# A change to a kernel

A Trainium2 kernel in raw Bass. Each change is traced through the code before it is run; then its result is given, and at the end why.

## The inputs

From the reference program:

~~~python
D_MODEL = 1024
BATCH = 1
SEQ = 2048
DEPTH = 2
GRID_W = 64
CTX_LEN = 256
D_MIX = 1024
FOUR_GROUPS = 4
FOUR_DIM = 64
D_FOUR = FOUR_GROUPS * FOUR_DIM
NA_HEADS = 6
NA_HEAD_DIM = 64
D_NA = NA_HEADS * NA_HEAD_DIM
NA_KH = 8
NA_KW = 16
GLA_HEADS = 4
GLA_DK = 48
GLA_DV = 96
D_GLA_K = GLA_HEADS * GLA_DK
D_GLA_V = GLA_HEADS * GLA_DV
GLA_RANK = 16
GLA_TAU = 16.0
GLA_CHUNK = 64
ROPE_BASE = 10000.0
EPS = 1e-6
IN_SIZES = (D_FOUR, D_FOUR, D_NA, D_NA, D_NA, D_NA, D_GLA_K, D_GLA_K, D_GLA_V, D_GLA_V, GLA_RANK, GLA_RANK)
D_IN = sum(IN_SIZES)
IN_SPLITS = tuple(int(s) for s in np.cumsum(IN_SIZES)[:-1])
_first_inputs = first_inputs
_narrow_inputs = first_inputs
DEPTH_2 = 1
N_HEADS = 8
HEAD_DIM = 64
ATTN_WIDTH = N_HEADS * HEAD_DIM
DILATIONS = ((128, 1), (512, 4), (2048, 16))
BLK = 128
ROPE_THETA = 10000.0
GMLP_GROUPS = 4
GMLP_WIDTH = D_MODEL // 2
GMLP_GROUP_DIM = GMLP_WIDTH // GMLP_GROUPS
CHUNK = 128
IN_COLS = 4 * ATTN_WIDTH + 3 * GMLP_WIDTH
def setup_inputs(seed=0):
    out = dict(first_inputs(seed))
    for name, value in second_inputs(seed + 1).items():
        if name != "x":
            out[name + "_2"] = value
    return out
def setup_inputs(seed=0):
    import zlib
    import numpy as np
    out = dict(_drawn_inputs(seed))
    spreads = {}
    factors = {'ctx': 3.016,
     'q_norm_2': 8.0,
     'k_norm_2': 8.0,
     'ln_v_g_2': 5.587,
     'ln_v_b_2': 6.109,
     'b_spatial_2': 2.918,
     'g_ple_2': 2.861,
     'b_ple_gate_2': 2.991}
    for name, (base, spread) in spreads.items():
        noise = np.random.default_rng([zlib.crc32(name.encode()), seed]).standard_normal(out[name].shape)
        drawn = base * np.exp(spread * noise) if base else spread * noise
        out[name] = __import__('jax').numpy.asarray(drawn.astype(out[name].dtype))
    for name, factor in factors.items():
        out[name] = (out[name] * factor).astype(out[name].dtype)
    return out
~~~

## The kernel

This version passes the check below. Parts that the changes do not touch are left out, as marked.

~~~python
import math
import numpy as np
import concourse.bass as bass
from concourse import mybir
from contextlib import contextmanager
F32 = mybir.dt.float32
F32R = mybir.dt.float32r
I32 = mybir.dt.int32
ALU = mybir.AluOpType
ACT = mybir.ActivationFunctionType
AX = mybir.AxisListType
D = 1024
# ... lines 13 to 71 left out
            self.stored.normed(sp, 2 * h)
            self.stored.normed(sp, 2 * h + 1)
        sp.dma_start(self.xb[h % 3], self.src(g).rearrange("(t p) d -> p t d", p=128)[:, t:t + 2, :]).then_inc(self.x_in[h % 3], 16)
    def squares(self, act, h, out):
        act.wait_ge(self.x_in[h % 3], 16 * (h // 3 + 1))
        for t in range(2):
            act.activation(out[:, :], self.xb[h % 3][:, t, :], ACT.Square, accum_out=self.ss[:, h % 2, t:t + 1])
            act.drain()
        act.activation(self.ss[:, h % 2, 2:4], self.ss[:, h % 2, 0:2], ACT.Sqrt, scale=1.0 / D, bias=self.eps[:, 0:1]).then_inc(self.ss_ok, 1)
    def norm(self, dve, h):
        nc, ss = self.nc, self.ss
        dve.wait_ge(self.ss_ok, h + 1)
        nc.vector.reciprocal(ss[:, h % 2, 2:4], ss[:, h % 2, 2:4])
        dve.drain()
        for t in range(2):
            last = nc.vector.tensor_scalar(self.xb[h % 3][:, t, :], self.xb[h % 3][:, t, :], ss[:, h % 2, 2 + t:3 + t], None, ALU.mult)
        last.then_inc(self.xn_ok, 1)
def ada_phase(nc, io, keep, tokens):
    with phase(nc, "ada") as P:
        cs = keep["cs"]
        wk = [P.sb(f"w{k}", [128, 2 * D]) for k in range(KC)]
        cw = P.sb("cw", [128, KC, 32])
        brow = P.sb("brow", [128, 512])
        arow = P.sb("arow", [128, 512])
        nw = P.sb("nw", [128, KC])
        acc = P.ps("acc")
        tp = P.ps("tp")
        sq = P.ps("sq", (128, 1024))
        w_in = [P.sem(f"w_in{k}") for k in range(KC)]
# ... lines 101 to 107 stand in the diff
                for k in range(KC):
                    sp.dma_start(wk[k][:, :], wv[0:1, k, :, 0:2 * D].rearrange("a p n -> p (a n)")).then_inc(w_in[k], 16)
                    if k in (4, 6):
                        tokens.load(sp, k // 2 - 2)
                sp.wait_ge(bz_ok, 1)
                for n in range(4):
                    for r in range(2):
                        sp.dma_start(brow[32 * n + r:32 * n + r + 1, :], io["b_ada"][0:1, n * 512:(n + 1) * 512]).then_inc(b_in, 16)
                sp.dma_start(nw[:, :], io["norm_wT"][0:1, :, :].rearrange("a p k -> p (a k)")).then_inc(b_in, 16)
            @block.gpsimd
            def _(pool):
                nc.gpsimd.memset(cw[:, :, :], 0.0).then_inc(z_ok, 1)
                nc.gpsimd.memset(brow[:, :], 0.0).then_inc(bz_ok, 1)
            @block.scalar
            def _(act):
                act.wait_ge(c_in, 16)
                act.activation(cs[:, :, :], cs[:, :, :], ACT.Silu)
                act.drain()
                act.wait_ge(z_ok, 1)
                act.activation(cw[:, :, 0:2], cs[:, :, :], ACT.Copy).then_inc(c_ok, 1)
                for h in range(2):
                    tokens.squares(act, h, sq)
            @block.tensor
            def _(pe):
                pe.wait_ge(c_ok, 1)
                for k in range(KC):
                    pe.wait_ge(w_in[k], 16)
                    for n in range(4):
                        last = nc.tensor.matmul(acc[32 * n:32 * n + 32, :], cw[:, k, :], wk[k][:, n * 512:(n + 1) * 512],
# ... lines 137 to 381 left out
            if kk == 2:
                pool.wait_ge(self.hi_dve, h + 1)
            else:
                pool.wait_ge(self.hi_act, 2 * h + kk // 2 + 1)
            k2 = slice(2 * kk, 2 * kk + 2)
            self.nc.gpsimd.tensor_tensor(self.hT.lo[:, k2, self.cols(h)], self.tm[0 if kk == 2 else 1 + kk // 2],
                                         self.hT.hi[:, k2, self.cols(h)].bitcast(F32), ALU.subtract).then_inc(self.lo_ok, 1)
    def done(self, eng):
        eng.wait_ge(self.tp_ok, 4 * self.NH)
        eng.wait_ge(self.lo_ok, 3 * self.NH)
def norm_project_cm(P, nc, tokens, hT, ident, scale_of, shift_of, normed, ahead, w, dst, ends, area, rotation, mod=None):
    NC, NH = len(ends), LT // 256
    pair = [(c, a, min(a + 512, ends[c])) for a in range(0, LT, 512) for c in (0, 1) if a < ends[c]]
    blocks = pair + [(c, a, min(a + 512, ends[c])) for c in range(2, NC) for a in range(0, ends[c], 512)]
    used = [[n for n, x in enumerate(blocks) if x[0] == c] for c in range(NC)]
    first, last_use = [u[0] for u in used], [u[-1] for u in used]
    reach = [max(x[2] for x in blocks[:n + 1]) // 256 for n in range(len(blocks))]
    tokens.xb.append(area[1][:, 0:2 * D].rearrange("p (t d) -> p t d", t=2))
    xb, x_in, xn_ok = tokens.xb, tokens.x_in, tokens.xn_ok
    tm = [area[1][:, 2 * D + 512 * j:2 * D + 512 * (j + 1)].rearrange("p (k t) -> p k t", k=2) for j in range(3)]
    raw = [P.sb(f"raw{j}", [128, KC, 128]) for j in range(2)]
    wb = [Split(P.sb, f"wb{j}", [128, KC, 128]) for j in range(2)]
    zo = [P.sb(f"zo{j}", [128, 512]) for j in range(4)]
    tp = [P.ps(f"ntp{b}") for b in range(2)]
    acc = [P.ps(f"acc{b}") for b in range(4)]
    w_in = [P.sem(f"w_in{j}") for j in range(2)]
    z_out = [P.sem(f"z_out{j}") for j in range(4)]
    tp_ok, tp_dve, tp_act = [P.sem(n) for n in ("tp_ok", "tp_dve", "tp_act")]
    first_ok, hi_dve, hi_act, lo_ok = [P.sem(n) for n in ("first_ok", "hi_dve", "hi_act", "lo_ok")]
# ... lines 411 to 417 stand in the diff
                if h >= 3:
                    sp.wait_ge(tp_ok, 4 * (h - 2))
                tokens.load(sp, h)
            def load(c):
                if c >= 2:
                    sp.wait_ge(w_ok, c - 1)
                sp.dma_start(raw[c % 2][:, :, :], w(c)).then_inc(w_in[c % 2], 16)
            if normed:
                rows(0)
                rows(1)
            load(0)
            rows(2)
            load(1)
            rows(3)
            def store(n):
                c, a, b = blocks[n]
                if n in rotation.at:
                    sp.wait_ge(rotation.rot_ok, rotation.at[n] + 1)
                else:
                    sp.wait_ge(ev_act if n % 2 else ev_dve, n // 2 + 1)
                sp.dma_start(dst(c, a, b), zo[n % 4][:, 0:b - a]).then_inc(z_out[n % 4], 16)
            for n, (c, a, b) in enumerate(blocks):
                if n + 4 < NH:
                    rows(n + 4)
                if n == 3:
                    load(2)
                elif n == first[c] and c >= 2 and c + 1 < NC:
                    load(c + 1)
                elif n == first[c] and c + 1 == NC:
# ... lines 447 to 655 left out
            act.wait_ge(self.b_out, 16 * u)
        act.activation(g, self.bank[u % 4][:, 0:w], ACT.Identity, bias=self.ba[:, 2 * d + hh:2 * d + hh + 1]).then_inc(self.g_ev, 1)
        act.drain()
        act.activation(s, g, ACT.Abs)
        act.drain()
        act.activation(s, s, ACT.Exp, scale=-1.0)
        act.drain()
        act.activation(s, s, ACT.Ln, bias=1.0).then_inc(self.ln_ok, 1)
    def dve(self, dve, u):
        hh, d, a, w = self.place(u)
        g, s, nc = self.g[:, 0:w], self.s[:, 0:w], self.nc
        dve.wait_ge(self.ln_ok, u + 1)
        nc.vector.scalar_tensor_tensor(s, g, 0.0, s, ALU.min, ALU.subtract)
        dve.drain()
        if d == 0:
            nc.vector.tensor_tensor_scan(g, self.start[:, 0:w], s, 0.0, ALU.mult, ALU.add).then_inc(self.b_ok, 1)
        else:
            nc.vector.tensor_tensor_scan(g[:, ::-1], self.start[:, 0:w], s[:, ::-1], 0.0, ALU.mult, ALU.add).then_inc(self.b_ok, 1)
    def finished(self, sp):
        sp.wait_ge(self.b_out, 16 * 20)
def project_tm(P, nc, hT, first, w, dst, widths, funcs, tiles, heads=None, spatial=None, decays=None, turn=None):
    n_chunks, width = len(funcs), max(widths)
    at = [sum(tiles[:c]) for c in range(n_chunks + 1)]
    raw, w_in = first.raw, first.w_in
    wb = Split(P.sb, "tw", [128, KC, width])
    zo = [P.sb(f"tz{j}", [128, width]) for j in range(3)]
    acc = [P.ps(f"tacc{b}") for b in range(3)]
    k_used = P.sem("k_used")
    hi_ok, lo_dve, lo_pool = P.sem("hi_ok"), P.sem("lo_dve"), P.sem("lo_pool")
# ... lines 685 to 691 stand in the diff
                turn.load(sp, 0)
                first.load(sp)
                turn.load(sp, 1)
                heads.load(sp)
            if decays:
                decays.load(sp)
            def load(c):
                sp.wait_ge(lo_dve, KC // 2 * c)
                sp.wait_ge(lo_pool, KC // 2 * c)
                sp.dma_start(raw[:, :, 0:widths[c]], w(c)).then_inc(w_in, 16)
            for c in range(n_chunks):
                if c + 1 < n_chunks:
                    load(c + 1)
                if turn and c == 1:
                    turn.done(sp)
                    spatial.load(sp)
                for t in range(tiles[c]):
                    n = at[c] + t
                    if turn and c == 0 and t % 2 == 0 and t // 2 + 2 < turn.NH:
                        turn.load(sp, t // 2 + 2)
                    if decays and n - 2 in decays.at:
                        decays.store(sp, decays.at[n - 2])
                    if n in units:
                        heads.finished(sp, units[n])
                    elif spatial and c == n_chunks - 1:
                        spatial.finished(sp, t)
                    else:
                        sp.wait_ge(ev, n + 1)
                    sp.dma_start(dst(c, t), zo[n % 3][:, 0:widths[c]]).then_inc(z_out[n % 3], 16)
# ... lines 721 to 927 left out
    def bias(self, nc, dve):
        nc.vector.memset(self.table[0][:, :, 512:512 + LC], 0.0)
        dve.wait_ge(self.lines_in, 16 * 6)
        dve.wait_ge(self.near_in, 16 * NA_H * QR)
        self.build(dve, 0)
def fourier_phase(nc, l, io, keep, na):
    with phase(nc, f"four{l}") as P:
        dch = P.sb("dch", [128, 2, 2, 256])
        wf = P.sb("wf", [128, 2, 256])
        w2 = P.sb("w2", [128, 2, 512])
        fx = P.sb("fx", [128, 2, LT])
        d1 = P.sb("d1", [128, N2, 3, 128])
        d2 = P.sb("d2", [128, 2, 128])
        dc = P.sb("dc", [128, 2, 2, 256])
        NAB = N2 if na.last else N2 + 2
        LF = LX if na.last else LT
        ab = P.sb("ab", [128, N2 + 2, 512])
        yo = [P.sb(f"yo{j}", [128, 512]) for j in range(4)]
        fo = P.sb("fo", [128, NX, 256])
        acc = [P.ps(f"acc{b}") for b in range(6)]
        fx_in, w_in, d1_in, d2_in, w2_mm, w2_ok, ab_mm, ab_dve, ab_act, y_mm, y_ev, o_mm, o_ev = [P.sem(s) for s in (
            "fx_in", "w_in", "d1_in", "d2_in", "w2_mm", "w2_ok", "ab_mm", "ab_dve", "ab_act", "y_mm", "y_ev",
            "o_mm", "o_ev")]
        y_out = [P.sem(f"y_out{j}") for j in range(4)]
        yi_in = [[P.sem(f"yi_in{h}{j}") for j in range(4)] for h in range(2)]
        NY = N2 // 2
        ystore = io["four_y"].rearrange("(h p u) c -> h p u c", h=2, u=NY)
        yload = io["four_y"].rearrange("(h r) (x c) -> h (r x) c", h=2, x=2)
# ... lines 956 to 962 stand in the diff
                sp.dma_start(wf[:, :, :], io["w_four"][l:l + 1, :, :, :].rearrange("a p k n -> p (a k) n")).then_inc(w_in, 16)
                sp.dma_start(fx[:, :, 0:LF], io["zcm"][0:2, :, 0:LF].rearrange("c p t -> p c t")).then_inc(fx_in, 16)
                sp.dma_start(d1[:, :, :, :], io["dft_1"]).then_inc(d1_in, 16)
                sp.dma_start(d2[:, :, :], io["dft_2"]).then_inc(d2_in, 16)
                sp.dma_start(dc[:, :, :, :], io["dft_ctx"]).then_inc(d2_in, 16)
                na.load_lines(sp, io)
                na.load_tokens(sp, io)
                def load_y(h):
                    sp.wait_ge(y_mm, NY * (h + 1))
                    for j in range(4):
                        sp.wait_ge(y_out[j], 32 * (h + 1))
                    for j in range(4):
                        sp.dma_start(ab[:, 4 * j:4 * j + 4, 256 * h:256 * h + 256],
                                     yload[h, j * 512:(j + 1) * 512, :].rearrange("(a p) c -> p a c", p=128)).then_inc(yi_in[h][j], 16)
                for i in range(2 * NY):
                    sp.wait_ge(y_ev, i + 1)
                    sp.dma_start(ystore[i // NY, :, i % NY, :], yo[i % 4][:, :]).then_inc(y_out[i % 4], 16)
                    if i == NY + 1:
                        load_y(0)
                load_y(1)
                for n in range(1, NX, 2):
                    sp.wait_ge(o_ev, first + 5 + n // 4)
                    sp.dma_start(mix[n, :, :, :], fo[:, n, :]).then_inc(na.four_sp, 16)
            @block.gpsimd
            def _(pool):
                na.clear(nc, pool)
                na.load_bias(pool, l, io)
                for r in range(QR):
# ... lines 991 to 1099 left out
def neighbourhood_phase(nc, l, io, keep, na, pre):
    with phase(nc, f"na{l}") as P:
# ... lines 1102 to 1108 left out
        pt = [P.sb(f"pt{j}", [128, 2, 6, 128]) for j in range(2)]
        ot = [P.sb(f"ot{j}", [128, 128]) for j in range(2)]
        st = P.sb("st", [128, 2, NA_H, 4])
        rd = P.sb("rd", [128, 2, NA_H])
        o = [P.sb(f"o{j}", [128, D_NA]) for j in range(2)]
        sp_ps = P.ps("sp", (128, 1536))
        tpa, tpb = [P.ps(f"tpa{j}") for j in range(2)], P.ps("tpb")
        ops, otp = P.ps("ops"), P.ps("otp")
        (vc_in, c_mm, s_mm, m_ok, e_ok, ta_mm, tb_mm, ta_ev, tb_ev, pv_mm, ot_ev, back_mm, o_ev) = [P.sem(s) for s in (
            "vc_in", "c_mm", "s_mm", "m_ok", "e_ok", "ta_mm", "tb_mm", "ta_ev", "tb_ev", "pv_mm", "ot_ev", "back_mm", "o_ev")]
        o_out = [P.sem(f"o_out{j}") for j in range(2)]
        v_in = [P.sem(f"v_in{j}") for j in range(2)]
        windows = na.windows
        NWIN = len(windows)
        tiles = windows + [None] * (0 if na.last else LC // 128)
        units = [(i, h) for i in range(len(tiles)) for h in range(NA_H)]
        NU = len(units)
        NP = NU // 2
        first = 4 * NA_H
        kind_of = [na.kinds.index(w.kind) for w in windows]
        first_tile = [kind_of.index(y) for y in range(len(na.kinds))]
        v_loaded = [sum(len(w.parts) for w in windows[i % 2:i + 1:2]) for i in range(NWIN)]
        def width(i):
            return tiles[i].width if tiles[i] else 0
        def key_tiles(i, h):
            out, c0 = [], LC if h % 2 else 0
            ctx = 0 if h % 2 else width(i)
            if tiles[i]:
                for j, (_, _, nk) in enumerate(tiles[i].chunks()):
# ... lines 1138 to 1144 stand in the diff
                    w = windows[i]
                    if i >= 2:
                        sp.wait_ge(pv_mm, NPT * (i - 1))
                    for j, (r, n, nk) in enumerate(w.chunks()):
                        src = io["ztm"][0:LX, 1024:1024 + D_NA].rearrange("(r c) d -> r c d", c=GRID)[r:r + n, w.m0:w.m0 + w.nc, :]
                        sp.dma_start(v[i % 2][0:nk, j, :], src).then_inc(v_in[i % 2], 16)
                load_v(0)
                sp.dma_start(vc[:, :, :], io["ztm"][LX:LT, 1024:1024 + D_NA].rearrange("(t p) c -> p t c", p=128)).then_inc(vc_in, 16)
                load_v(1)
                for i, w in enumerate(tiles):
                    if i == 2:
                        na.four_stored(sp)
                        pre.load(sp, io)
                    if i + 2 < NWIN:
                        load_v(i + 2)
                    sp.wait_ge(o_ev, i + 1)
                    dst = w.query_rows(io["mix"][:, 256:640]) if w else io["mix"][LX + (i - NWIN) * 128:LX + (i - NWIN + 1) * 128, 256:640]
                    sp.dma_start(dst, o[i % 2][:, :]).then_inc(o_out[i % 2], 16)
                for j in range(2):
                    sp.wait_ge(o_out[j], 16 * (len(tiles) // 2))
            @block.gpsimd
            def _(pool):
                def queries(i):
                    if i >= 3:
                        pool.wait_ge(s_mm, NPT * (i - 2))
                    na.queries(nc, i)
                nc.gpsimd.memset(na.table[1][:, :, 512:512 + LC], 0.0).then_inc(na.zero_ok, 1)
                for i in range(len(tiles)):
                    if i >= 1 and i + 2 < len(tiles):
# ... lines 1174 to 1336 left out
def gla_phase(nc, l, io, keep, wo, pre):
# ... lines 1338 to 1343 left out
    with phase(nc, f"gla{l}") as P:
        mask = P.sb("mask", [128, 2, CH], I32)
        twice, after, flat = P.sb("twice", [128, CH]), P.sb("after", [128, CH]), P.sb("flat", [128, 2, CH])
# ... lines 1347 to 1354 left out
        S = P.sb("S", [128, 2, NCH, GDV])
        NQ = LT // GDV
        S_rest = P.sb("S_rest", [128, LT])
        asum = [P.sb(f"asum{j}", [128, 2, CH]) for j in range(2)]
        o = [P.sb(f"o{j}", [128, 2 * GDV]) for j in range(4)]
        score = [P.ps(f"score{j}", (128, 2, 512)) for j in range(2)]
        bank = [score[n // 2][:, n % 2, :] for n in range(4)] + [P.ps(f"bank{n}") for n in range(4, 8)]
        aps = [[bank[2 * j + h] for h in range(2)] for j in range(2)]
        ops_of = lambda g: bank[6:8] if g >= NO + 3 and (g - NO) % 2 else bank[4:6]
        ups = [[[bank[b] for b in pair] for pair in ((6, 7), (0, 1), (2, 3), (4, 5), (6, 7), (6, 7), (6, 7))], [bank[6:8]] * 7]
        back_bank = lambda hh, j: bank[6 + j % 2 if hh else 4 + j % 4]
        UB = 5
        batches = [range(s0, min(s0 + UB, NCH - 1)) for s0 in range(0, NCH - 1, UB)]
        NB = len(batches)
        NS = NCH - 1
        tiles = linear_tiles(l)
        def steps_needed(n):
            return max(order[0].index(2 * n + 1), order[1].index(2 * n))
        QW, QB = LQ // 4, (3, 4)
        build = {5 + 2 * i: i for i in range(NB)}
        pieces = {3: (0, 1), 4: (2, 3), 5: (4, 5), 7: (6,), 9: (7,)}
        def state(hh, d, c):
            if hh == 0:
                return S[:, d, c, :]
            n = 2 * order[d].index(c) + d
            return (k, S_rest, q)[n // NQ][:, n % NQ * GDV:(n % NQ + 1) * GDV]
        names = ("cst_in",
                 "exp_q", "exp_k", "qd_ok", "kd_ok", "kte_ok", "kte_pool", "kt_mm", "kt_ev", "u_mm", "s_ok", "a_mm", "a_ok", "i_mm", "o_mm", "o_ok")
        m = {n: P.sem(n) for n in names}
        b_in = [P.sem(f"b{d}_in") for d in range(2)]
        q_in, k_in = P.sem("q_in"), P.sem("k_in")
        v_in = [P.sem(f"v_in{j}") for j in range(3)]
# ... lines 1387 to 1393 stand in the diff
                    t0, t1 = ((13, NT), (0, 3), (3, 13))[j]
                    sp.dma_start(v[:, t0:t1, :], io["ztm"][128 * t0:128 * t1, 1024 + D_NA:TM].rearrange("(t p) c -> p t c", p=128)).then_inc(v_in[j], 16)
                for cc in range(2):
                    sp.dma_start(mask[64 * cc:64 * cc + 64, :, :],
                                 io["gla_mask"][64 * cc:64 * cc + 64, :, 64 * cc:64 * cc + 64]).then_inc(m["cst_in"], 16)
                load_values(0)
                load_values(1)
                sp.dma_start(qd[1][0][:, :], decay_sums(io, 1, 0)).then_inc(b_in[0], 16)
                sp.dma_start(k[:, :], io["zcm"][11, :, :]).then_inc(k_in, 16)
                load_values(2)
                sp.dma_start(qd[1][1][:, :], decay_sums(io, 1, 1)).then_inc(b_in[1], 16)
                sp.dma_start(q[:, 0:LQ], io["zcm"][9, :, 0:LQ]).then_inc(q_in, 16)
                wo.load_norm(sp, l, io)
                for g in range(2 * NO):
                    hh, n = g // NO, tiles[g % NO]
                    if g == NO:
                        sp.wait_ge(m["o_ok"], NO)
                    if NO <= g < NO + KC:
                        wo.load_row(sp, l, io, g - NO)
                    if g == NO + 4:
                        sp.wait_ge(o_out[NO % 4], 16 * (NO // 4 + 1))
                        wo.load_first(sp, l, io)
                    sp.wait_ge(m["o_ok"], g + 1)
                    sp.dma_start(io["mix"][n * 128:(n + 1) * 128, 640 + hh * 192:640 + (hh + 1) * 192],
                                 o[g % 4][:, :]).then_inc(o_out[g % 4], 16)
                for j in range(4):
                    sp.wait_ge(o_out[j], 16 * (NO // 2))
            @block.tensor
            def _(pe):
# ... lines 1423 to 1744 left out
def out_phase(nc, l, io, keep, wo, stored):
    NO = NX if l == DEPTH - 1 else NT
    xin = lambda t: (io["xres"][t * 128:(t + 1) * 128, :] if l else
                     io["x"][t * 128:(t + 1) * 128, :] if t < NX else io["ctx"][(t - NX) * 128:(t - NX + 1) * 128, :])
    last_layer = l == DEPTH - 1
    NXB = len(stored.xo)
    LAG = 3 if last_layer else 2
    seq = output_tiles(l)
    with phase(nc, f"out{l}") as P:
        gate = P.sb("gate", [128, 2, D])
        gw = wo.gw
        mx = [wo.mx, P.sb("mx1", [128, D])]
        gt = [wo.gt, P.sb("gt1", [128, D])]
        x = [P.sb(f"x{j}", [128, D]) for j in range(NXB)]
        mT = [Split(P.sb, f"mT{j}", [128, KC, 128]) for j in range(2)]
        y = P.sb("y", [128, D])
        sq = P.sb("sq", [128, GH, GDV])
        ss = P.sb("ss", [128, 2, 2, GH])
        junk = P.sb("junk", [128, D])
        nb = P.sb("nb", [128, 2, 2])
        xn = [P.sb(f"xn{j}", [128, D]) for j in range(2)]
        sq_ok, rs_ok, xn_ok = [P.sem(n) for n in ("sq_ok", "rs_ok", "xn_ok")]
        xo, xno = stored.xo, stored.xno
        if last_layer:
            wrow = P.sb("wrow", [128, D])
            ns = P.sb("ns", [128, 2, 2])
        tp = [[P.ps(f"tp{j}{h}") for h in range(2)] for j in range(2)]
        acc = [[P.ps(f"acc{j}{h}") for h in range(2)] for j in range(2)]
        gate_in, ss_ok, sr_ok, m_ok, t_mm, t_dve, t_act, y_mm, y_ok, x_ok = [P.sem(s) for s in (
            "gate_in", "ss_ok", "sr_ok", "m_ok", "t_mm", "t_dve", "t_act", "y_mm", "y_ok", "x_ok")]
# ... lines 1775 to 1781 stand in the diff
                    rows = slice(seq[t] * 128, (seq[t] + 1) * 128)
                    if t >= 2:
                        sp.wait_ge(m_ok, t - 1)
                        sp.wait_ge(t_mm, t - 1)
                    if t >= 1:
                        sp.dma_start(mx[t % 2][:, :], io["mix"][rows, :]).then_inc(ld[t % 2], 16)
                        sp.dma_start(gt[t % 2][:, :], io["ztm"][rows, 0:D]).then_inc(ld[t % 2], 16)
                    if t >= NXB:
                        sp.wait_ge(xo[t % NXB], 16 * (t // NXB))
                        sp.wait_ge(xn_ok, t - NXB + 1)
                    sp.dma_start(x[t % NXB][:, :], xin(seq[t])).then_inc(xl[t % NXB], 16)
                    if t == 1:
                        for s in range(2):
                            sp.dma_start(gate[:, s, :], bcast_rows(gate_rows(io, l)[s, :], D)).then_inc(gate_in, 16)
                        if last_layer:
                            sp.dma_start(wrow[:, :], bcast_rows(io["norm_f"], D)).then_inc(wrow_in, 16)
                sp.wait_ge(xn_ok, NO)
                sp.dma_start(normed_rows(io, seq[NO - 1]), xn[(NO - 1) % 2][:, :]).then_inc(stored.last, 16)
            @block.gpsimd
            def _(pool):
                def store_normed(t):
                    pool.wait_ge(xn_ok, t + 1)
                    pool.dma_start(normed_rows(io, seq[t]), xn[t % 2][:, :]).then_inc(xno[t % 2], 16)
                for t in range(NO):
                    pool.wait_ge(x_ok, t + 1)
                    pool.dma_start(io["xres"][seq[t] * 128:(seq[t] + 1) * 128, :], x[t % NXB][:, :]).then_inc(xo[t % NXB], 16)
                    if t >= 2:
                        store_normed(t - 2)
# ... lines 1810 to 2129 left out
def branch_phase(nc, io, keep, fw):
# ... lines 2131 to 2142 left out
    with phase(nc, "br") as P:
# ... lines 2144 to 2154 left out
        S = [[P.ps(f"S{h}{j}") for j in range(2)] for h in range(2)]
        T = [P.ps(f"T{a}") for a in range(2)]
        O, OT = P.ps("O"), P.ps("OT")
        (band_in, s_mm, m_ok, e_ok, x_mm, x_ev, pv_mm, ot_ev, back_mm, o_ev) = [P.sem(n) for n in (
            "band_in", "s_mm", "m_ok", "e_ok", "x_mm", "x_ev", "pv_mm", "ot_ev", "back_mm", "o_ev")]
        t_mm = [P.sem(f"t_mm{a}") for a in range(2)]
        t_ev = [P.sem(f"t_ev{a}") for a in range(2)]
        ld = [P.sem(f"ld{j}") for j in range(5)]
        lv = [P.sem(f"lv{j}") for j in range(5)]
        out = [P.sem(f"out{j}") for j in range(6)]
        def rows(n):
            br, r, c, b = blocks[n]
            return io["branch"][br].rearrange("(n r) c -> r n c", r=r)[c, b * 128:(b + 1) * 128, :]
        def value_rows(n):
            br, r, c, b = blocks[n]
            w = 8 * r
            return io["z2"].rearrange("(m i r) c -> r i m c", r=r, i=16 // r)[c, :, b * w:(b + 1) * w, D:D + 512]
        def halves(n):
            return (0, 1) if blocks[n][3] else (1,)
        def slots(s):
            n, pairs = steps[s]
            return [(p, w) for p in pairs for w in halves(n)]
        def spans(s):
            n, pairs = steps[s]
            w = 128 * len(halves(n))
            return [(p, w * j // 256, w * j % 256, w) for j, p in enumerate(pairs)]
        def queries(h, p, n):
            _, r, c, b = blocks[n]
            return qT[64 * h:64 * h + 64, p, c + r * 128 * b:c + r * (128 * (b + 1) - 1) + 1:r]
        def keys(h, p, n, b0):
# ... lines 2185 to 2191 stand in the diff
                def load_x(t):
                    if t >= 5:
                        sp.wait_ge(x_mm, 2 * t - 8)
                    sp.dma_start(x[t % 5][:, :], io["z2"][t * 128:(t + 1) * 128, 0:D]).then_inc(ld[t % 5], 16)
                def load_v(n):
                    if n >= 5:
                        sp.wait_ge(pv_mm, ends[n - 4] + 1)
                    sp.dma_start(vp[n % 5][:, :], value_rows(n)).then_inc(lv[n % 5], 16)
                for n in range(2):
                    load_x(n)
                load_v(0)
                for n in range(2, 5):
                    load_x(n)
                for n in range(1, 3):
                    load_v(n)
                for n in range(NB):
                    if n + 5 < NX:
                        load_x(n + 5)
                    if n + 3 < NB:
                        load_v(n + 3)
                    if n % 4 == 2 and n // 4 < KC:
                        fw.load(sp, io, raw, n // 4)
                    if n == NB - 8:
                        fw.load_spatial(sp, io)
                    sp.wait_ge(o_ev, n + 1)
                    sp.dma_start(rows(n), o[n % 6][:, :]).then_inc(out[n % 6], 16)
                for j in range(6):
                    sp.wait_ge(out[j], 16 * (NB // 6))
            @block.tensor
# ... lines 2221 to 2362 left out
                for s in range(NS + 2):
                    if s + AHEAD < NU:
                        taken(s + AHEAD)
                    if s + 1 < NS:
                        exps(s + 1)
                    if 1 <= s <= NS:
                        values_out(s - 1)
                    if s - 2 in ends:
                        n = steps[s - 2][0]
                        act.wait_ge(back_mm, s - 1)
                        act.activation(o[n % 6][:, 0:512], O[:, :], ACT.Copy).then_inc(o_ev, 1)
def mixed_phase(nc, io, keep, fw):
    with phase(nc, "mo") as P:
        wo = fw.wo
        ws, tril, bs, cst_in, sto = fw.ws, fw.tril, fw.bs, fw.spatial_in, fw.sto
        wsT = P.sb("wsT", [128, 4, 128])
        ob = [P.sb(f"ob{j}", [128, 3, ORW]) for j in range(3)]
        z = [P.sb(f"z{j}", [128, 4, 512]) for j in range(3)]
        h = [P.sb(f"h{j}", [128, D]) for j in range(3)]
        mx = [P.sb(f"mx{j}", [128, D]) for j in range(2)]
        mT = [Split(P.sb, f"mT{j}", [128, KC, 128]) for j in range(2)]
        sm = P.sb("sm", [128, 8, 3, HB])
        junk = P.sb("junk", [128, D])
        accO = [[P.ps(f"accO{j}{i}") for i in range(2)] for j in range(2)]
        TD, TE, SG = P.ps("TD"), P.ps("TE"), P.ps("SG")
        (wsT_mm, wsT_ok, ed_ok, ex_ok, sg_mm, sg_ev, mx_ok, t_mm, hi_act, t_ev, o_mm, h_ok, sq_ok) = [P.sem(n) for n in (
            "wsT_mm", "wsT_ok", "ed_ok", "ex_ok", "sg_mm", "sg_ev", "mx_ok", "t_mm", "hi_act", "t_ev", "o_mm", "h_ok", "sq_ok")]
        ldz = [P.sem(f"ldz{j}") for j in range(3)]
        ldo = [P.sem(f"ldo{j}") for j in range(3)]
# ... lines 2392 to 2398 stand in the diff
                    if t >= 3:
                        sp.wait_ge(mx_ok, t - 2)
                    sp.dma_start(z[t % 3][:, :, :].rearrange("p a b -> p (a b)"), io["z2"][rows(t), 1536:WB]).then_inc(ldz[t % 3], 16)
                    sp.dma_start(ob[t % 3][:, :, :], io["branch"][:, rows(t), :].rearrange("b p c -> p b c")).then_inc(ldo[t % 3], 16)
                load(0)
                load(1)
                for t in range(NX):
                    if t + 2 < NX:
                        load(t + 2)
                    if 3 <= t < KC + 5:
                        fw.load_gate(sp, io, t - 3)
            @block.gpsimd
            def _(pool):
                def load_h(t):
                    if t >= 3:
                        pool.wait_ge(sto[t % 3], 16 * (t // 3))
                    pool.dma_start(h[t % 3][:, :], io["xres"][rows(t), :]).then_inc(ldh[t % 3], 16)
                for t in range(3):
                    load_h(t)
                for t in range(NX):
                    pool.wait_ge(h_ok, t + 1)
                    pool.wait_ge(sq_ok, t + 1)
                    pool.dma_start(io["xres"][rows(t), :], h[t % 3][:, :]).then_inc(sto[t % 3], 16)
                    if 1 <= t and t + 2 < NX:
                        load_h(t + 2)
            @block.tensor
            def _(pe):
                def spatial(t):
                    pe.wait_ge(ldz[t % 3], 16 * (t // 3 + 1))
# ... lines 2428 to 2553 left out
                for t in range(NX):
                    if t + 1 < NX:
                        take(t + 1)
                    if t + 2 < NX:
                        weights(t + 2)
                    if t >= 1:
                        square(t - 1)
                square(NX - 1)
def last_phase(nc, io, keep, fw):
    with phase(nc, "fin") as P:
        gp = P.sb("gp", [128, KC])
        bg = P.sb("bg", [128, D])
        h = [P.sb(f"h{j}", [128, D]) for j in range(4)]
        hn = [P.sb(f"hn{j}", [128, D]) for j in range(2)]
        hT = [Split(P.sb, f"hT{j}", [128, KC, 128]) for j in range(2)]
        pl = [P.sb(f"pl{j}", [128, 256]) for j in range(2)]
        plT = [Split(P.sb, f"plT{j}", [128, 2, 128]) for j in range(2)]
        sg = [P.sb(f"sg{j}", [128, D]) for j in range(2)]
        wl = P.sb("wl", [128, 4, D], F32R)
        accG = [P.ps(f"accG{i}") for i in range(2)]
        accP = [P.ps(f"accP{i}") for i in range(2)]
        TD, TE, TP = P.ps("TD"), P.ps("TE"), P.ps("TP")
        hi = lambda k: fw.wo.hi[:, k, :] if k < KC else fw.wo.lo[:, k - KC, :]
        lo = lambda k: fw.wo.lo[:, k + 2, :] if k < KC - 2 else wl[:, k - KC + 2, :]
        (cst_in, rs_ok, r_ok, w_hi, w_dve, w_pool, hn_ok, t_mm, p_mm, hi_act, t_ev, g_mm, pl_mm, gb_ok, sg_ok, out_ok) = [P.sem(n) for n in (
            "cst_in", "rs_ok", "r_ok", "w_hi", "w_dve", "w_pool", "hn_ok", "t_mm", "p_mm", "hi_act", "t_ev", "g_mm", "pl_mm",
            "gb_ok", "sg_ok", "out_ok")]
        ldh = [P.sem(f"ldh{j}") for j in range(4)]
        ldp = [P.sem(f"ldp{j}") for j in range(2)]
# ... lines 2583 to 2589 stand in the diff
                    if t >= 4:
                        sp.wait_ge(out[t % 4], 16 * (t // 4))
                    fw.stored(sp, t)
                    sp.dma_start(h[t % 4][:, :], io["xres"][rows(t), :]).then_inc(ldh[t % 4], 16)
                    if t >= 2:
                        sp.wait_ge(p_mm, t - 1)
                    sp.dma_start(pl[t % 2][:, :], io["p2"][rows(t), :]).then_inc(ldp[t % 2], 16)
                for t in range(NX):
                    load(t)
                    if t == 0:
                        sp.dma_start(gp[:, :], io["g_ple_T"]).then_inc(cst_in, 16)
                        sp.dma_start(bg[:, :], bcast_rows(io["b_ple_gate"], D)).then_inc(cst_in, 16)
            @block.gpsimd
            def _(pool):
                for k in range(1, KC + 2, 2):
                    pool.wait_ge(w_hi, k + 1)
                    nc.gpsimd.tensor_tensor(lo(k), fw.rows[:, k, :], hi(k).bitcast(F32), ALU.subtract).then_inc(w_pool, 1)
                for t in range(NX):
                    pool.wait_ge(out_ok, t + 1)
                    pool.dma_start(io["out"][0, rows(t), :], h[t % 4][:, :]).then_inc(out[t % 4], 16)
                for j in range(4):
                    pool.wait_ge(out[j], 16 * (NX // 4))
            @block.tensor
            def _(pe):
                def spread(t):
                    pe.wait_ge(ldp[t % 2], 16 * (t // 2 + 1))
                    if t >= 1:
                        pe.wait_ge(t_ev, t)
                    for k in range(2):
# ... lines 2619 to 2767 left out
                                lambda k, g: keep["scale"][:, k, g // 4:g // 4 + 1],
                                lambda k, g: keep["shift"][:, k, g // 4:g // 4 + 1], l > 0, first.load,
                                lambda c: io["w_cm"][l * CM + order[c], :, :, :], lambda c, a, b: io["zcm"][order[c], :, a:b], ends, [area, late],
                                Rotation(P, nc, io, area, (2, 3, 4, 5)), None if last else Modulation(P, nc, io, keep, late))
            with phase(nc, f"tm{l}") as P:
                tiles = [NX if last else NT] * 2 + [NT] * 2
                project_tm(P, nc, hT, first, lambda c: io["w_gate" if c < 2 else "w_val"][l * 2 + c % 2, :, :, :],
                           lambda c, t: io["ztm"][t * 128:(t + 1) * 128, (c * 512 if c < 2 else 256 + c * 384):(c * 512 + 512 if c < 2 else 640 + c * 384)],
                           [512, 512, 384, 384], [ACT.Silu] * 2 + [ACT.Copy] * 2, tiles, decays=DecaySums(P, nc, l, io, tiles))
    with phase(nc, f"pre{l}") as Q:
        pre = LinearInputs(Q, nc)
        with phase(nc, f"nain{l}") as P:
            na = Neighbourhood(P, last)
            fourier_phase(nc, l, io, keep, na)
            pre.place(P, LX if last else LT)
            neighbourhood_phase(nc, l, io, keep, na, pre)
        with phase(nc, f"wo{l}") as P:
            wo = OutputWeights(P, nc, l, pre)
            gla_phase(nc, l, io, keep, wo, pre)
            out_phase(nc, l, io, keep, wo, stored)
def program(nc, io):
    keep = {
        "ident": nc.alloc_sbuf_tensor("ident", [128, 128], F32),
        "eps": nc.alloc_sbuf_tensor("eps", [128, 1], F32),
        "cs": nc.alloc_sbuf_tensor("cs", [128, KC, 2], F32),
        "shift": nc.alloc_sbuf_tensor("shift", [128, KC, 2], F32),
        "scale": nc.alloc_sbuf_tensor("scale", [128, KC, 2], F32),
        "g_in": nc.alloc_sbuf_tensor("g_in", [128, KC], F32),
# ... lines 2796 to 2802 stand in the diff
                sp.dma_start(keep["g_in"][:, :], io["g_in_T"]).then_inc(g_in, 16)
                sp.wait_ge(ident_in, 16)
                sp.wait_ge(g_in, 16)
            @block.vector
            def _(dve):
                nc.vector.memset(keep["eps"][:, :], EPS).then_inc(eps_ok, 1)
                dve.wait_ge(eps_ok, 1)
    stored = None
    for l in range(DEPTH):
        before, stored = stored, TokenStores(nc, l, 7 if l == DEPTH - 1 else 5)
        first_layer(nc, l, io, keep, before, stored)
    second_block(nc, io, keep, stored)
def laid_out(a):
    f = lambda n: np.ascontiguousarray(a[n])
    sizes = (256, 256, 384, 384, 384, 384, 192, 192, 384, 384, 16, 16)
    at = np.cumsum((0,) + sizes)
    w = f("w_in")
    fx, fg, nq, nk, nv, ng, gq, gk, gv, gg, zf, zb = (w[:, :, at[i]:at[i + 1]] for i in range(12))
    def heads_padded(t, n=GH):
        out = np.zeros(t.shape[:-1] + (n, 64), t.dtype)
        out[..., :GDK] = t.reshape(t.shape[:-1] + (n, GDK))
        return out.reshape(t.shape[:-1] + (n * 64,))
    gqz = heads_padded(gq)
    gqz[..., GDK:64], gqz[..., 64 + GDK:128] = zf, zb
    cm = np.concatenate([fx, nq, nk, gqz, heads_padded(gk)], -1)
    def chunks(t, m):
        L = t.shape[0]
        return np.ascontiguousarray(t.reshape(L, KC, 128, -1, m).transpose(0, 3, 2, 1, 4).reshape(-1, 128, KC, m))
# ... lines 2831 to 2921 left out
~~~

## The check

Each version is built for the chip and then run in the instruction-level simulator with its race detector on. The run must end, and the outputs must be finite and agree with the reference within bounds. A version can fail by a data race, a semaphore race, a deadlock, NaN or inf, wrong values, a read of memory that it has not written, or a refusal by the build. The simulator fills memory that was never written with NaN and refuses most reads of bytes that still belong to an earlier tile.

## Change 1, to the kernel above

~~~diff
--- before.py
+++ after.py
@@ -101,7 +101,7 @@
         c_in, b_in, z_ok, bz_ok, c_ok, rows_ok, cols_ok, mm_ok = [P.sem(s) for s in (
             "c_in", "b_in", "z_ok", "bz_ok", "c_ok", "rows_ok", "cols_ok", "mm_ok")]
         wv = io["w_ada"].rearrange("l (k p) n -> l k p n", p=128)
-        with nc.Block() as block:
+        with nc.Block(no_gpsimd_drain=True) as block:
             @block.sync
             def _(sp):
                 sp.dma_start(cs[:, :, :], io["cT"]).then_inc(c_in, 16)
@@ -411,7 +411,7 @@
     mm_ok, ev_dve, ev_act, w_ok = [P.sem(s) for s in ("mm_ok", "ev_dve", "ev_act", "w_ok")]
     rotation.plan(blocks, tp)
     cols = lambda h: slice(256 * h, 256 * (h + 1))
-    with nc.Block() as block:
+    with nc.Block(no_gpsimd_drain=True) as block:
         @block.sync
         def _(sp):
             def rows(h):
@@ -685,7 +685,7 @@
     z_out = [P.sem(f"tz_out{j}") for j in range(3)]
     units = {n: u for u, n in enumerate(at[c] + t for c in range(n_chunks) if funcs[c] is None for t in range(tiles[c]))}
     mm_ok, ev = [P.sem(s) for s in ("tmm_ok", "tev")]
-    with nc.Block() as block:
+    with nc.Block(no_gpsimd_drain=True) as block:
         @block.sync
         def _(sp):
             if turn:
@@ -956,7 +956,7 @@
         first = 0 if na.last else 1
         NO = first + 8
         mix = io["mix"][0:LX, 0:256].rearrange("(a b c) d -> b a c d", a=16, b=16)
-        with nc.Block() as block:
+        with nc.Block(no_gpsimd_drain=True) as block:
             @block.sync
             def _(sp):
                 sp.dma_start(dch[:, :, :, :], io["dft_ch"]).then_inc(w_in, 16)
@@ -1138,7 +1138,7 @@
                     out.append((0, j, nk, c0))
                     c0 += nk
             return out + [(1, j, 128, ctx + j * 128) for j in range(LC // 128)]
-        with nc.Block() as block:
+        with nc.Block(no_gpsimd_drain=True) as block:
             @block.sync
             def _(sp):
                 def load_v(i):
@@ -1387,7 +1387,7 @@
         o_out = [P.sem(f"o_out{j}") for j in range(4)]
         def group(g):
             return range(4 * g, min(4 * g + 4, NT))
-        with nc.Block() as block:
+        with nc.Block(no_gpsimd_drain=True) as block:
             @block.sync
             def _(sp):
                 def load_values(j):
@@ -1775,7 +1775,7 @@
         gw_in, ld = wo.gw_in, [wo.ld, P.sem("ld1")]
         xl = [P.sem(f"xl{j}") for j in range(NXB)]
         wrow_in, res_ok, rms_ok = P.sem("wrow_in"), P.sem("res_ok"), P.sem("rms_ok")
-        with nc.Block() as block:
+        with nc.Block(no_gpsimd_drain=True) as block:
             @block.sync
             def _(sp):
                 for t in range(NO):
@@ -2185,7 +2185,7 @@
             _, r, c, b = blocks[n]
             w = 8 * r
             return kT[64 * h:64 * h + 64, p, c::r, w * (b + b0):w * (b + 1)].rearrange("p i (b m) -> p b i m", m=w)
-        with nc.Block() as block:
+        with nc.Block(no_gpsimd_drain=True) as block:
             @block.sync
             def _(sp):
                 sp.dma_start(nat[:, :], io["band"]).then_inc(band_in, 16)
@@ -2392,7 +2392,7 @@
         ldh = [P.sem(f"ldh{j}") for j in range(3)]
         NCST = 3
         rows = lambda t: slice(t * 128, (t + 1) * 128)
-        with nc.Block() as block:
+        with nc.Block(no_gpsimd_drain=True) as block:
             @block.sync
             def _(sp):
                 def load(t):
@@ -2583,7 +2583,7 @@
         out = [P.sem(f"out{j}") for j in range(4)]
         rows = lambda t: slice(t * 128, (t + 1) * 128)
         part = lambda k, i: (hi(k)[:, i * 512:(i + 1) * 512], lo(k)[:, i * 512:(i + 1) * 512])
-        with nc.Block() as block:
+        with nc.Block(no_gpsimd_drain=True) as block:
             @block.sync
             def _(sp):
                 def load(t):
@@ -2796,7 +2796,7 @@
     }
     with phase(nc, "start") as P:
         ident_in, eps_ok, g_in = P.sem("ident_in"), P.sem("eps_ok"), P.sem("g_in")
-        with nc.Block() as block:
+        with nc.Block(no_gpsimd_drain=True) as block:
             @block.sync
             def _(sp):
                 sp.dma_start(keep["ident"][:, :], io["ident"]).then_inc(ident_in, 16)
~~~

### Trace

1. Hunks in order. Each turns `nc.Block()` into `nc.Block(no_gpsimd_drain=True)`; no buffer, bank, shape, index or semaphore name changes.
- 101: `ada_phase`; Pool work on `cw`, `brow`, with `z_ok`, `bz_ok`.
- 411: `norm_project_cm`; Pool residuals into `hT.lo`, with `lo_ok`.
- 685: `project_tm`; Pool weight residuals, with `lo_pool`.
- 956: `fourier_phase`; Pool `na.clear`, `na.load_bias`.
- 1138: `neighbourhood_phase`; Pool memset of `na.table[1]`, `na.queries`.
- 1387: `gla_phase`; the Pool body is not printed.
- 1775: `out_phase`; Pool DMAs on `xo`, `xno`.
- 2185: `branch_phase`; the Pool body, if there is one, is not printed.
- 2392: `mixed_phase`; Pool DMAs on `ldh`, `sto`.
- 2583: `last_phase`; Pool residuals on `w_pool` and stores on `out`.
- 2796: `program`, phase `start`; no Pool body is visible in the printed part.

2. What is removed. By its name, the flag drops the Pool engine's drain at the block's end. The Trainium skill ("PSUM — Partial Sum Buffer") says that a drain waits for the engine to go fully idle, while a sequencer instruction waits only for dispatch. So a Pool instruction or Pool-issued DMA whose completion nobody waited on could still be running when the next block starts. The test for each block is whether every Pool access has a waited semaphore before its bytes or its semaphore are reused. Whether the end barrier itself remains is builder behaviour; the name speaks only of the drain.

3. `ada_phase`. The Pool issues two memsets: `cw` with `z_ok`, `brow` with `bz_ok`. ScalarE does `act.wait_ge(z_ok, 1)` before writing `cw[:, :, 0:2]`, and SP does `sp.wait_ge(bz_ok, 1)` before the eight row loads. Both engines must pass these waits before they reach the block's end, so both memsets have completed by then. This closes without the drain.

4. `norm_project_cm`. For each `h` there are three subtractions, each of which increments `lo_ok`. With NH trips the total is 3·NH. The printed `done` does `eng.wait_ge(self.lo_ok, 3 * self.NH)`, exactly the last increment, but of another object's own `lo_ok`, in `project_tm`. Could a smaller number of engines pass while one core of the Pool still writes? The Trainium skill ("GPSIMD Engine Reference") says an instruction completes only when all eight cores are done and the writes have landed, so the semaphore covers it. `done` is called as `turn.done(sp)` in `project_tm`. Within this phase matmuls over the last columns need `hT.lo` as an operand, so a consumer wait is required anyway. Pool work of `Rotation` and `Modulation`, if any, is not printed.

5. `project_tm`. SP's `load(c)` waits `lo_dve` and `lo_pool` at `KC // 2 * c`. With 4 chunks and KC = 8 the calls are c = 1, 2, 3, giving 4, 8, 12. The last chunk's residuals reach 16, which SP does not wait for. Is 16 awaited? The matmuls of chunk 3 read `wb.lo`; the PE wait is left out. SP's final store for n waits `ev, n + 1`, which follows those matmuls, and these need the residual data, so the last residuals precede the end through PE and the evacuation, provided that PE wait exists. The race detector already needs it in the version before, since PE and Pool are in the same block and a drain at the end cannot order them.

6. `fourier_phase`. Here data crosses blocks: `na` buffers live in the outer phase `nain`. The Pool does `na.clear(nc, pool)`, `na.load_bias(...)` and loads for QR. `bias` in the same block waits `self.lines_in, 16 * 6` and `self.near_in, 16 * NA_H * QR`, then builds. So the `near_in` loads of the Pool are received by VectorE within the block. Does `clear` have a waiter? Its target and increments are not printed. The Pool's part stores of the Fourier output are suggested by `na.four_sp` for SP, and the next phase has `na.four_stored(sp)` at i == 2, so DMA stores were already waited across the boundary by semaphore rather than by drain. `clear` comes first on the Pool queue.

7. `neighbourhood_phase`. `memset(na.table[1][...]).then_inc(na.zero_ok, 1)` carries a semaphore. `na.queries(nc, i)` produces operands for the score matmuls. SP waits `o_ev, i + 1` for every tile, and the last tile's output depends on its scores and hence on its queries. After that SP waits both `o_out`. The last query writes are therefore complete transitively. The reader of `zero_ok` is not printed; VectorE reads `table[1]` and needs it in this block.

8. `gla_phase`. The name `kte_pool` implies Pool compute with per-instruction semaphores. SP waits `m["o_ok"]` to 2·NO and then `sp.wait_ge(o_out[j], 16 * (NO // 2))`. Work feeding an output is covered. The Pool body is left out.

9. `out_phase`, the sharpest boundary. The Pool stores `x[t % NXB]` with `xo[t % NXB]` and the normalised rows with `xno[t % 2]`. The last stores are not waited in the printed part of the block, and `x` and `xn` are phase buffers that are freed afterwards. Can the next block overwrite them in flight? These semaphores belong to `stored` (`TokenStores`), allocated outside the phase, and it is passed to the next layer as `before` and to `second_block`. In the next norm loader, `self.stored.normed(sp, 2 * h)` and `(sp, 2 * h + 1)` precede each row load, and `fw.stored` plays the same part later. Row NO − 1 is even stored by SP with `stored.last`, which the SP drain may not complete as a DMA either. The design thus orders asynchronous stores by semaphore. Does a drain wait for DMA data? The Trainium skill says the completion semaphore is the ordering a kernel author has. Without the drain, reuse of `x` or `xn` bytes by the next layer's `cm` buffers rests on waits, likely inside `TokenStores`, which is not printed.

10. `branch_phase` prints SP waits on `o_ev` for each n and on all six `out[j]`. No Pool work is visible, so nothing outstanding is shown.

11. `mixed_phase`. `sto[t % 3]` is reached by three slots; the last three stores to `xres` remain open at the end. In `last_phase`, `fw.stored(sp, t)` precedes each `h` load, and `sto = fw.sto` outlives the phase. The new `h` loads touch bytes that may overlap old `h` buffers. The first loads wait only for store t, so all three old slots could still be read. Such DMA reads were equally asynchronous if the removed drain covers only engine work; if it covered the Pool's DMA queue too, this is the place at risk. The body of `fw.stored` is not printed.

12. `last_phase`. Nine-odd subtractions increment `w_pool`: k = 1, 3, 5, 7, 9, so 5. PE must use every `lo(k)`. The final stores are closed by `pool.wait_ge(out[j], 16 * (NX // 4))`: with NX = 16 that is 64 per slot, four stores each, the full count. The outputs have landed.

13. `start`. SP waits `ident_in` and `g_in`, VectorE waits `eps_ok`. Nothing is on the Pool in the printed lines.

14. Weighing. Printed Pool compute is signalled and consumed inside its block, and Pool DMAs that cross a boundary carry long-lived semaphores. The riskiest access is reuse of the `x`, `xn` and `h` bytes while Pool stores of `out_phase` and `mixed_phase` are in flight; the lines that answer it are `self.stored.normed(sp, ...)` and `fw.stored(sp, t)`. If those did not cover a reused slot, a data race would be the failure. No printed line shows a fault, so a pass is forecast.

Verdict before the run: it passes the check (chance of passing: 77 in 100).

### Result

The version failed with a data race.

~~~text
RaceCondition: Single-core race (core 0)
WRITE(hT_1_lo) without proper synchronization with prior op READ(out0_xn0) that updates tok0_xno0 to 144, but this WRITE only waited on tok0_xno0 >= 128. The prior op is SDMA packets on SWDGE queue 0 (qPoolDynamic) engines 0,1,2,3,4,5,6,7,8,9,10,11,12,13,14,15 (#172 on engine 0).
Prior Instruction I-13050 :  PL DMACopy wait:S[out0_xn_ok]>=17 out=[dt.float32@scr_z2_set+6882304:[[3584, 128], [1, 1024]]] in=[dt.float32@out0_xn0_set:[[1024, 128], [1, 1024]]] queue=qPoolDynamic mode=Copy oob_is_err=True cce_op=AluOpType.bypass single_packet=False ant_dge_precooked=False  update:S[tok0_xno0]+=16
Current Instruction I-15152 :  PL TensorTensor wait:S[cm1_hi_act]>=3 out=[dt.float32r@hT_1_lo_set+4864:[[18432, 128], [2304, 2], [1, 256]]] in=[dt.float32@cm1_area_set+2560:[[3584, 128], [1, 512]], dt.float32@hT_1_hi_set+4864:[[18432, 128], [2304, 2], [1, 256]]] op=AluOpType.subtract  update:S[cm1_lo_ok]++1
~~~

## Trying a fix

The message pairs the Pool store of `out0_xn0`, which brings `tok0_xno0` to 144, with a Pool subtraction into `hT_1_lo` in `cm1` that has waited only for 128. The store waits `out0_xn_ok` at 17, so it is tile 16, the ninth even tile: 9 · 16 = 144. Nothing printed waits for that count before the bytes of `xn` are reused; the drain ending `out_phase`'s block did, and hunk 1775 removed it. A repair must complete the Pool's last stores before the phase frees `x` and `xn`. The Pool body's tail there is left out, so that one drain is restored. `mixed_phase` has the same slip: stores 13, 14 and 15 still read `h` at the end. Its Pool body is printed, so waits on `sto` mend it.

~~~diff
--- before.py
+++ after.py
@@ -1776,5 +1776,5 @@
         xl = [P.sem(f"xl{j}") for j in range(NXB)]
         wrow_in, res_ok, rms_ok = P.sem("wrow_in"), P.sem("res_ok"), P.sem("rms_ok")
-        with nc.Block(no_gpsimd_drain=True) as block:
+        with nc.Block() as block:
             @block.sync
             def _(sp):
@@ -2422,4 +2422,6 @@
                     if 1 <= t and t + 2 < NX:
                         load_h(t + 2)
+                for j in range(3):
+                    pool.wait_ge(sto[j], 16 * len(range(j, NX, 3)))
             @block.tensor
             def _(pe):
~~~

The restored drain ends `out_phase` as in the passing version. In `mixed_phase` the 16 stores fall 6, 5 and 5 on the three slots, so the waits ask 96, 80 and 80, exactly what the printed stores supply, and cannot deadlock. No space changes. The remaining risk is a Pool DMA in a left-out body, such as the Fourier stores, that relied on another removed drain and was hidden by this first race. Chance of passing: 77 in 100.

The patched version passed the check.

The run confirms both edits together; no run tried the `mixed_phase` waits alone, so a race there is not proven, and the patched version was not run on a chip. The patch cures the fault. It gives up the flag, and any overlap it allowed, in `out_phase`, in both layers. "A repair must complete the Pool's last stores before the phase frees `x` and `xn`" is too strict: a wait in a later phase would do as well, if it is ordered before the first write over those bytes. "it is tile 16" is loose: 16 is the trip `t`, and the tile is `seq[16]`.

## Why change 1 failed

An SBUF source may be overwritten only by a write that is ordered after the DMA's read. This Pool subtraction is in no DMA ring, so ring order alone, with no wait, does not help it. A wait for the DMA's full semaphore count does, because by the Trainium skill ("DMA: Bandwidth & Descriptors") the full count means that all data has landed, while a smaller count does not tell which bytes have been moved. Before the change the drain at the end of `out_phase`'s block ordered the store before the write in the simulator, as the passes with that drain bear out. A chip could store wrong normalised rows if that store ran late. Whether the drain waits for DMA data there, the simulator pass does not settle.

The trace in hindsight. Step 9 found the right place: the last stores "are not waited in the printed part of the block, and `x` and `xn` are phase buffers that are freed afterwards". It left the reuse to unprinted waits inside `TokenStores`, and step 14 then let `self.stored.normed(sp, ...)` answer for it. That line, with 2h and 2h + 1, protects the rows that the next load reads, and `norm_project_cm` spreads those loads over its blocks while the Pool already rewrites `hT.lo`. A semaphore that lives long enough was taken for a wait that comes early enough, against the test set in step 2.

Step 11 saw the same pattern in `mixed_phase`, and step 14 listed the `h` bytes among the riskiest accesses but still forecast a pass because no printed line showed a fault. The patched version waits on `sto` there, so the runs leave that suspicion untested. Step 14's statement that cross-boundary DMAs "carry long-lived semaphores" closes nothing by itself. Step 12's "Nine-odd subtractions" is five, as its own list shows.

To carry over. When a block-end drain is removed, list each Pool instruction and each Pool-issued DMA that may still read or write a phase buffer at the block's end, and find what orders it before the first conflicting access to the freed bytes, by any engine. For a DMA followed by a compute write, a wait for its full count that is ordered before the write serves. A tile-by-tile wait placed for the DRAM rows guards the SBUF source only against writes that are ordered after that wait.
